# A change to a kernel

A Trainium2 kernel in Tile. Each change is traced through the code before it is run; then its result is given, and at the end why.

## The inputs

From the reference program:

~~~python
D_MODEL = 1024
BATCH = 1
SEQ = 1024
DEPTH = 1
CHUNK = 64
D_MIX = D_MODEL
N_GROUPS = 4
GW = D_MIX // N_GROUPS
HEAD_DIM = 64
N_HEADS_GROUP = GW // HEAD_DIM
ATTN_LEFT_CHUNKS = 8
N_BAND = ATTN_LEFT_CHUNKS + 1
REL_CLIP = 256
ATTN_SCALE = HEAD_DIM ** -0.5
NEG_INF = -1e30
RWKV_W_RANK = 32
RWKV_A_RANK = 32
RWKV_G_RANK = 64
RWKV_GN_EPS = HEAD_DIM * 1e-5
LRU_CONV = 4
LRU_C = 8.0
LRU_BLOCKS = N_HEADS_GROUP
LRU_BLOCK_DIM = GW // LRU_BLOCKS
ATTN_COLS = 3 * GW
HGRN_COLS = 4 * GW
RWKV_COLS = 3 * GW + RWKV_W_RANK + RWKV_A_RANK + RWKV_G_RANK
LRU_COLS = 2 * GW
D_IN = ATTN_COLS + HGRN_COLS + RWKV_COLS + LRU_COLS
MLP_HIDDEN = 4 * D_MODEL
RMS_EPS = 1e-6
kernel_name = 'hybrid_chunk_causal_block'
~~~

The reference program's inputs, by name, type and shape:

~~~text
x: float32 [1, 1024, 1024]
norm_mix_pre: float32 [1, 1024]
norm_mix_post: float32 [1, 1024]
norm_mlp_pre: float32 [1, 1024]
norm_mlp_post: float32 [1, 1024]
w_in: float32 [1, 1024, 3200]
w_out: float32 [1, 1024, 1024]
attn_rel_bias: float32 [1, 4, 513]
hgrn_lb_logits: float32 [1, 256]
hgrn_norm: float32 [1, 256]
rwkv_mu: float32 [1, 896]
rwkv_w0: float32 [1, 256]
rwkv_w2: float32 [1, 32, 256]
rwkv_a0: float32 [1, 256]
rwkv_a2: float32 [1, 32, 256]
rwkv_g2: float32 [1, 64, 256]
rwkv_k_k: float32 [1, 256]
rwkv_k_a: float32 [1, 256]
rwkv_r_k: float32 [1, 4, 64]
rwkv_ln_w: float32 [1, 256]
rwkv_ln_b: float32 [1, 256]
lru_conv_w: float32 [1, 4, 256]
lru_conv_b: float32 [1, 256]
lru_wa: float32 [1, 4, 64, 64]
lru_ba: float32 [1, 256]
lru_wx: float32 [1, 4, 64, 64]
lru_bx: float32 [1, 256]
lru_lambda: float32 [1, 256]
mlp_w1: float32 [1, 1024, 4096]
mlp_w2: float32 [1, 4096, 1024]
~~~

## The kernel

This version passes the check below. Parts that the changes do not touch are left out, as marked.

~~~python
import math
from contextlib import ExitStack
import concourse.bass as bass
import concourse.tile as tile
from concourse import mybir
from concourse._compat import with_exitstack
F32 = mybir.dt.float32
F32R = mybir.dt.float32r
BF16 = mybir.dt.bfloat16
I32 = mybir.dt.int32
AF = mybir.ActivationFunctionType
ALU = mybir.AluOpType
AX = mybir.AxisListType
MULT, ADD, SUB, MAX, MIN = ALU.mult, ALU.add, ALU.subtract, ALU.max, ALU.min
PSUM = bass.MemoryType.PSUM
DRAM = bass.MemoryType.DRAM
P = 128
D = 1024
SEQ = 1024
TH = 512
NK = 8
NHID = 32
NA, NB, NC, ND = 16, 11, 6, 5
NHI, NLO = 8, 9
PB = {"fm": 2, "pa": 2, "py": 1, "pb": 2, "ph": 1}
CH = 64
RMS_EPS = 1e-6
GN_EPS = 64 * 1e-5
GELU_C = math.sqrt(2.0 / math.pi)
DECAY_C = math.exp(-0.5)
PRIO_UP = 200
PRIO_REST = 150
NFILL = 4
NWR, NHL, NHO, NS1, NHL2, NHL3, NHO2, NY, NT = 4, 6, 2, 6, 5, 4, 3, 4, 4
KORD = ((0, 1, 2, 3, 4, 5, 6, 7), (4, 5, 6, 7, 2, 3, 0, 1))
PO0 = (("fm", "fm", "pa", "pa"), ("fm", "fm", "pa", "pa"))
PO1 = (("fm", "fm", "pa", "pa"), ("py", "fm", "pa", "ph"))
GSUM = (1, 5)
ENGR = (1, 1)
ENGB = (0, 1, 1, 0, 0, 0, 0)
GROUPS = (1, 3, 4, 4, 3)
ORDER = ("RALH", "RHAL")
PRIO = {"p1": 130, "R1": 200, "Rs00": 535, "Ah30": 730, "Rs11": 30, "Hq0": 400, "Ah11": 400, "At1": 400,
        "Lg11": 15, "At0": 700, "Lx0": 485, "Hz00": 400, "A0": 30, "Ah01": 400, "Rk11": 85, "Hs10": 30,
        "Hz01": 160, "L0": 30, "Or0": 400, "Ah21": 260, "Ol1": 400, "Or1": 370, "Hs11": 45, "Rn1": 200,
        "Lg00": 60, "st": 400, "Rs10": 60, "Ah10": 100, "Rk31": 415, "Oh0": 200, "Ri1": 535, "Ah20": 60,
        "Rk01": 100}
LEVELS = (32, 16, 8, 4, 2, 1)
VEC = {}
_n = 0
for _name, _w in (("g_pre", 8), ("g_mlp", 8), ("mu", 7), ("w0", 2), ("a0", 2), ("k_k", 2), ("k_a", 2),
                  ("cw", 8), ("cb", 2), ("ba", 2), ("bx", 2)):
    VEC[_name] = _n
    _n += _w
NVEC = _n
W_LO, W_K, W_R, W_V = 2560, 2048, 1792, 2304
H_Q, H_F, H_I, H_G = 768, 1024, 1280, 1536
A_Q, A_K, A_V = 0, 256, 512
L_X, L_G = 2688, 2944
def win_groups():
    fm = [W_LO, W_K, W_K + P, W_R, W_R + P, W_V, W_V + P, H_F, H_F + P, H_Q, H_Q + P]
    out = [(c, P) for c in fm]
    out += [(H_I, 256), (H_G, 256)]
    out += [(c, P) for c in (A_K, A_K + P, A_Q, A_Q + P)]
    out += [(A_V, 256)]
    out += [(c, P) for c in (L_X, L_X + P, L_G, L_G + P)]
    return out
@with_exitstack
def body(ctx: ExitStack, tc: tile.TileContext, A: dict, out: bass.AP, dbg=None, stop_after=None):
    nc = tc.nc
    V, S, G, T = nc.vector, nc.scalar, nc.gpsimd, nc.tensor
    const = ctx.enter_context(tc.tile_pool(name="const", bufs=1))
    dram = ctx.enter_context(tc.tile_pool(name="dram", bufs=1, space=DRAM))
    small = ctx.enter_context(tc.tile_pool(name="small", bufs=2))
    uid = [0]
    sec = ExitStack()
    def at(*key):
        sec.close()
        n = PRIO.get("".join(map(str, key)), 0)
        if n:
            sec.enter_context(tc.high_priority(offset=n))
    def nm(base):
        uid[0] += 1
        return f"{base}_{uid[0]}"
    def bank(name, tag="pa"):
        return psp.tile([P, 512], F32, tag=tag, name=nm(name), bufs=PB[tag])
    def load(name, shape, pool=const):
        t = pool.tile(shape, F32, tag=name, name=name)
        nc.sync.dma_start(t[:], A[name])
        return t
    vecs = const.tile([P, NVEC], F32, tag="vecs", name="vecs")
    ident = const.tile([P, P], F32, tag="ident", name="ident")
    ones = const.tile([P, P], F32, tag="ones", name="ones")
    G.memset(ones[:], 1.0)
    bcol = const.tile([P, 4], F32, tag="bcol", name="bcol")
# ... lines 96 to 99 left out
    warm = const.tile([P, 1], F32, tag="warm", name="warm")
    S.activation(warm[:], bcol[:, 0:1], AF.Sqrt)
    B_EPS, B_LN, B_4EPS, B_GN = (bcol[:, i:i + 1] for i in range(4))
    def vec(name, i=0):
        c = VEC[name] + i
        return vecs[:, c:c + 1]
    consts = {}
    def load_consts():
# ... lines 108 to 111 left out
        lm = ub("lm")[:, 0:6 * CH]
        nc.sync.dma_start(lm, A["lmask"])
        lm8 = keep.tile([P, 6 * CH], mybir.dt.uint8, tag="lm8", name="lm8")
        V.tensor_copy(lm8[:], lm)
        consts["lmask"] = lm8
        om = keep.tile([P, 25], F32, tag="om", name="om")
        V.tensor_scalar(om[:, 0:7], vecs[:, VEC["mu"]:VEC["mu"] + 7], -1.0, 1.0, MULT, ADD)
        V.tensor_scalar(om[:, 9:11], vecs[:, VEC["k_k"]:VEC["k_k"] + 2], -1.0, None, MULT)
        for i, name in ((13, "bx"), (15, "k_k"), (17, "k_a"), (21, "w0"), (23, "a0")):
            V.tensor_scalar(om[:, i:i + 2], vecs[:, VEC[name]:VEC[name] + 2], 0.5, None, MULT)
        V.tensor_scalar(om[:, 19:21], om[:, 17:19], -1.0, 1.0, MULT, ADD)
        consts["om"] = om
    def wraw(src):
        raw = wpool[0].tile([P, 1024], F32, tag="wr", name=nm("wr"), bufs=2)
        nc.sync.dma_start(raw[:], src)
        return raw
    def wload(src, eng=None):
        return wparts(wraw(src), eng)
    def wparts(raw, eng=None):
        wp = wpool[0]
        hi = wp.tile([P, 1024], F32R, tag="wh", name=nm("wh"))
        S.copy(hi[:], raw[:])
        lo = wp.tile([P, 1024], F32R, tag="wl", name=nm("wl"))
        (eng or G).tensor_tensor(lo[:], raw[:], hi[:].bitcast(F32), SUB)
        return hi, lo
    def split(eng_lo, hi, lo, src, scale=None):
        S.copy(hi, src)
        eng_lo.tensor_tensor(lo, src, hi.bitcast(F32), SUB)
    part1 = ctx.enter_context(ExitStack())
    wpool = [part1.enter_context(tc.tile_pool(name="wp", bufs=2))]
    psp_ = ctx.enter_context(ExitStack())
    psp = psp_.enter_context(tc.tile_pool(name="psp", bufs=1, space=PSUM))
    hp = part1.enter_context(tc.tile_pool(name="hp", bufs=8))
    ma = part1.enter_context(tc.tile_pool(name="ma", bufs=2))
    right = ctx.enter_context(ExitStack())
    keep = right.enter_context(tc.tile_pool(name="keep", bufs=1, side="right"))
    mx = right.enter_context(tc.tile_pool(name="mx", bufs=2, side="right"))
    def u(name, dt=F32):
        return ma.tile([P, 512], dt, tag="ua", name=nm(name), bufs=NA)
    def u3(name, w, dt=F32):
        return ma.tile([P, 512 // w, w], dt, tag="ua", name=nm(name), bufs=NA)
    def ub(name, dt=F32):
        return mx.tile([P, 512], dt, tag="ub", name=nm(name), bufs=NB)
    def uc(name, dt=F32):
        return mx.tile([P, 512], dt, tag="uc", name=nm(name), bufs=NC)
    def ud(name, dt=F32):
        return mx.tile([P, 512], dt, tag="ud", name=nm(name), bufs=ND)
    def ud3(name, w, dt=F32):
        return mx.tile([P, 512 // w, w], dt, tag="ud", name=nm(name), bufs=ND)
    def ub3(name, w, dt=F32):
        return mx.tile([P, 512 // w, w], dt, tag="ub", name=nm(name), bufs=NB)
    def w4(name, shape):
        return mx.tile(shape, F32, tag="w4", name=nm(name), bufs=2)
    early = {}
    lastc = keep.tile([P, 7], F32, name="lastc")
    x3c = [keep.tile([P, 3], F32, name=f"x3c{j}") for j in range(2)]
    hlast = [keep.tile([P, 1], F32, name=f"hlast{j}") for j in range(2)]
    kk = [keep.tile([P, SEQ], F32, name=f"kk{j}") for j in range(2)]
    vv = keep.tile([P, NK, 256], F32, name="vv")
    sp8 = keep.tile([P, 4], F32, name="sp8")
    zqs = [keep.tile([P, 4, 2, CH], F32, name=f"zq{i}") for i in range(2)]
    rs_ = [keep.tile([P, 4], F32, name=f"rs{i}") for i in range(2)]
    rb_ = [keep.tile([P, TH], F32, name=f"rb{i}") for i in range(2)]
    Sbds = [keep.tile([P, 2, P], F32, name=f"Sbd{i}") for i in range(2)]
    hS = [keep.tile([P, CH], F32, name=f"hS{j}") for j in range(2)]
    wsrc = {}
    off = 0
    for c, w in win_groups():
        wsrc[c] = [A["win"][off + i] for i in range(w // P)]
        off += w // P
    x1d = dram.tile([SEQ, D], F32, name="x1d")
    mixd = [dram.tile([NK, P, TH], F32, name=f"mixd{i}") for i in range(2)]
    def parts_in(hf, k, h):
        hi = hp.tile([P, TH], F32R, tag="hh", name=nm("hh"), bufs=NHI)
        S.mul(hi[:], h[:], vec("g_pre", k))
        lo = hp.tile([P, TH], F32R, tag="hl", name=nm("hl"), bufs=NLO)
        V.scalar_tensor_tensor(lo[:], h[:], vec("g_pre", k), hi[:].bitcast(F32), MULT, SUB)
        return hi, lo
    def xload(hf, k, tile):
        h = tile([P, TH], F32, name=nm("xT"))
        nc.sync.dma_start(h[:], A["xT"][:, k, hf * TH:(hf + 1) * TH])
        return h
    def inv_rms(pss, rs):
        S.activation(rs[:], pss, AF.Sqrt, bias=B_EPS, scale=1.0 / D)
        V.reciprocal(rs[:], rs[:])
    def spread(hf):
        rb = bank("rb")
        for t in range(4):
            dg = small.tile([P, P], F32, tag="pdg", name=nm("pdg"))
            V.tensor_scalar(dg[:], ident[:], rs_[hf][:, t:t + 1], None, MULT)
            T.matmul(rb[:, t * P:(t + 1) * P], ones[:], dg[:], start=True, stop=True)
        S.copy(rb_[hf][:], rb[:])
    def prep0():
        nc.sync.dma_start(vecs[:], A["vecs"])
        cols = W_LO, W_K
        hs, xs, ws = [], [], []
        for k in range(NK):
            xs.append(xload(0, k, lambda s, d, name: hp.tile(s, d, tag="hl", name=name, bufs=NLO)))
            if k < 2:
                ws.append(wraw(wsrc[cols[k]][0]))
        nc.sync.dma_start(ident[:], A["ident"])
        for k, h in enumerate(xs):
            hs.append(parts_in(0, k, h))
            if k < 2:
                early[cols[k]] = wparts(ws[k], (V, G)[k])
# ... lines 217 to 220 left out
    def stats(hf):
        ss = small.tile([P, 4, 2], F32, tag="prs", name=nm("prs"))
        for t in range(4):
            for n in range(2):
                xt = ub("xsq")
                nc.sync.dma_start(xt[:], A["x"][hf * TH + t * P:hf * TH + (t + 1) * P, n * 512:(n + 1) * 512])
                S.activation(xt[:], xt[:], AF.Square, accum_out=ss[:, t, n:n + 1])
        V.tensor_tensor(rs_[hf][:], ss[:, :, 0], ss[:, :, 1], ADD)
        inv_rms(rs_[hf][:], rs_[hf])
    def prep1():
        hs = []
        for k in range(NK):
            h = xload(1, k, lambda s, d, name: hp.tile(s, d, tag="hl", name=name, bufs=NLO))
            hs.append(parts_in(1, k, h))
        return hs
    done = {}
    def proj_pair(hs, *cols):
        w = [early.pop(c) if c in early else wload(wsrc[c][0]) for c in cols]
        pss = [bank("fm", "fm") for _ in cols]
        for k in range(NK):
            for ps, (wh, wl) in zip(pss, w):
                mm_in(ps, wh, wl, hs, k)
        done.update(zip(cols, pss))
    def mm_in(ps, wh, wl, hs, k):
        hi, lo = hs[k]
        ks = slice(k * P, (k + 1) * P)
        T.matmul(ps[:], wh[:, ks], hi[:], start=(k == 0), stop=False, skip_group_check=True)
        T.matmul(ps[:], wl[:, ks], hi[:], start=False, stop=False, skip_group_check=True)
        T.matmul(ps[:], wh[:, ks], lo[:], start=False, stop=(k == NK - 1), skip_group_check=True)
    def proj_fm(hs, col):
        if col in done:
            return done.pop(col)
        wh, wl = wload(wsrc[col][0])
        ps = bank("fm", "fm")
        for k in range(NK):
            mm_in(ps, wh, wl, hs, k)
        return ps
    def proj_tm(hs, col):
        pss = [bank("tm", "fm") for _ in range(2)]
        for i, src in enumerate(wsrc[col]):
            wh, wl = wload(src)
            for t in range(4):
                tsl = slice(t * P, (t + 1) * P)
                o = pss[t // 2][:, 256 * (t % 2):256 * (t % 2) + 256]
                for kk in range(4):
                    k = i * 4 + kk
                    hi, lo = hs[k]
                    cs = slice(kk * 256, (kk + 1) * 256)
                    last = k == NK - 1
                    T.matmul(o, hi[:, tsl], wh[:, cs], start=(k == 0 and t % 2 == 0), stop=False, skip_group_check=True)
                    T.matmul(o, lo[:, tsl], wh[:, cs], start=False, stop=False, skip_group_check=True)
                    T.matmul(o, hi[:, tsl], wl[:, cs], start=False, stop=last, skip_group_check=True)
        return [pss[t // 2][:, 256 * (t % 2):256 * (t % 2) + 256] for t in range(4)]
    def mask(i):
        return consts["masks"][:, i * P:(i + 1) * P]
    def c3(ap, t=CH):
        return ap.rearrange("p (c t) -> p c t", t=t)
    rw_state = {}
    def rwkv_shift(hf, ps, j, name):
        om = consts["om"]
        pc = u("pcs")
        V.tensor_tensor(pc[:], ps[:], rb_[hf][:], MULT)
        tmp = u("shtmp")
        S.activation(tmp[:], pc[:], AF.Identity, scale=om[:, j:j + 1])
        xs = u(name)
        V.scalar_tensor_tensor(xs[:, 1:TH], pc[:, 0:TH - 1], vec("mu", j), tmp[:, 1:TH], MULT, ADD)
        if hf == 0:
            V.tensor_copy(xs[:, 0:1], tmp[:, 0:1])
            V.tensor_copy(lastc[:, j:j + 1], pc[:, TH - 1:TH])
        else:
            V.scalar_tensor_tensor(xs[:, 0:1], lastc[:, j:j + 1], vec("mu", j), tmp[:, 0:1], MULT, ADD)
        return xs
    def rwkv(hf, hs):
# ... lines 294 to 298 left out
        S.activation(lot[0:32, :], xlo[0:32, :], AF.Tanh)
        S.copy(lot[32:64, :], xlo[32:64, :])
        S.activation(lot[64:128, :], xlo[64:128, :], AF.Tanh, scale=0.5)
        G.tensor_scalar(lot[64:128, :], lot[64:128, :], 0.5, 0.5, MULT, ADD)
        al, be, kt, rt, vt = [], [], [], [], []
        pbon = bank("pbon")
        lam = small.tile([P, 2, 8], F32, tag="lam", name=nm("lam"))
        for j in range(2):
# ... lines 307 to 309 left out
            sg = u("sg")
            S.activation(sg[:], pw[:], AF.Tanh, scale=0.5, bias=om[:, 21 + j:22 + j])
            V.tensor_scalar(sg[:], sg[:], 0.5, 0.5, MULT, ADD)
            pa = bank("pa")
# ... lines 314 to 318 left out
            E = u("E")
# ... lines 320 to 338 left out
            n2 = small.tile([P, 8], F32, tag="n2", name=nm("n2"))
# ... lines 340 to 372 left out
        bon = small.tile([P, 16], F32, tag="bon", name=nm("bon"))
        S.copy(bon[:], pbon[:, 0:16])
        def prod(lh, rh, uu, p, name):
            ps = bank(name)
            for i in range(2):
                for j in range(2):
                    q = i * 2 + j
                    tsl = slice((2 * uu + i) * P, (2 * uu + i + 1) * P)
                    T.matmul(ps[:, q * P:(q + 1) * P], lh[j][64 * p:64 * p + 64, tsl],
                             rh[j][64 * p:64 * p + 64, tsl], start=True, stop=True)
            return ps[:].rearrange("p (n t) -> p n t", t=P)
# ... lines 384 to 396 left out
        d1 = dram.tile([64, 32, 32], F32, tag="d1", name=nm("d1"), bufs=2)
        d2 = dram.tile([2, 64, 32, 32], F32, tag="d2", name=nm("d2"), bufs=2)
# ... lines 399 to 404 left out
        X = u3("X", 16)
# ... lines 406 to 422 left out
        XT = w4("XT", [P, 16, CH])
# ... lines 424 to 453 left out
        st = small.tile([P, 16, 6], F32, tag="st", name=nm("st"), bufs=1)
        mv = small.tile([P, 16, 2], F32, tag="mv", name=nm("mv"), bufs=1)
        for uu in range(2):
            for i in range(2):
# ... lines 458 to 479 left out
                Rs = mx.tile([P, 256], F32, tag="Rs", name=nm("Rs"), bufs=2)
                Us = mx.tile([P, 256], F32, tag="Us", name=nm("Us"), bufs=2)
# ... lines 482 to 491 left out
                for cc in range(2):
# ... lines 493 to 496 left out
                    if Sbd is not None:
# ... lines 498 to 502 left out
                        SL = mx.tile([P, 2, P], F32, tag="SL", name=nm("SL"), bufs=1)
# ... lines 504 to 539 left out
        rstd = small.tile([P, 16], F32, tag="grs", name=nm("grs"), bufs=1)
# ... lines 541 to 565 left out
        to_mix(ysb, hf, 4, u, "pa")
    def to_mix(y, hf, f0, tile2k, ptag):
        for j in range(2):
            pm = bank("pm", ptag)
            for t in range(4):
                T.transpose(pm[:, t * P:(t + 1) * P], y[t // 2][:, t % 2, j * P:(j + 1) * P], ident[:])
            m = tile2k("mx")
            S.copy(m[:], pm[:])
            nc.sync.dma_start(mixd[hf][f0 + j], m[:])
    def hgrn(hf, hs):
# ... lines 576 to 578 left out
        kp = mx.tile([P, 2, 512], F32, tag="kp", name=nm("kp"), bufs=1)
# ... lines 580 to 587 left out
        for j in range(2):
            f, key = fs[j], kp[:, j, :]
            lf = ub("lf")
            V.scalar_tensor_tensor(lf[:], f[:], 0.0, key, MIN, SUB)
            V.tensor_tensor(key, lf[:], f[:], SUB)
            S.activation(key, key, AF.Exp, bias=B_LN)
            cum = f
            V.tensor_tensor_scan(cum[:], consts["cmask"][:], lf[:], 0.0, MULT, ADD)
            fq.append((key, cum))
        at("Hq", hf)
        for j in range(2):
# ... lines 599 to 601 left out
            q2 = ub("q2")
            S.activation(q2[:], q[:], AF.Tanh, scale=0.5)
            V.scalar_tensor_tensor(q2[:], q2[:], 1.0, q[:], ADD, MULT)
            fq[j] = (*fq[j], q2)
        at("Hv", hf)
        iv = [ub3("iv", P) for _ in range(2)]
        gg = [ub3("gg", P) for _ in range(2)]
        pi = proj_tm(hs, H_I)
        for t in range(4):
            for j in range(2):
                S.mul(iv[j][:, t, :], pi[t][:, j * P:(j + 1) * P], rs_[hf][:, t:t + 1])
        pg = proj_tm(hs, H_G)
        for t in range(4):
            th = ub("th")
            g = th[:, 256:512]
            S.mul(g, pg[t], rs_[hf][:, t:t + 1])
            S.activation(th[:, 0:256], g, AF.Tanh, scale=0.5)
            for j in range(2):
                js = slice(j * P, (j + 1) * P)
                V.scalar_tensor_tensor(gg[j][:, t, :], th[:, js], 1.0, g[:, js], ADD, MULT)
        for j in range(2):
            key, cum, q2 = fq[j]
            at("Hz", j, hf)
            G.tensor_tensor(gg[j][:], gg[j][:],
                            consts["hnorm"][:, j * P:(j + 1) * P].unsqueeze(1).to_broadcast([P, 4, P]), MULT)
            att = [ub3("att", P) for _ in range(2)]
            for p in range(2):
                G.memset(att[p][:], 0.0)
            for li, h in enumerate(LEVELS):
# ... lines 631 to 633 left out
                if h > 1:
                    c4 = v4(cum[:])
                    ref = c4[:, :, 0, h - 1:h].to_broadcast([P, TH // (2 * h), h])
                    G.tensor_tensor(z4[:, :, 1, :], c4[:, :, 1, :], ref, SUB)
                    G.tensor_tensor(z4[:, :, 0, :], ref, c4[:, :, 0, :], SUB)
                    S.activation(z[:], z[:], AF.Exp)
                    V.tensor_tensor(z4[:, :, 0, :], z4[:, :, 0, :], v4(key)[:, :, 0, :], MULT)
                else:
                    G.tensor_tensor(z4[:, :, 1, :], v4(cum[:])[:, :, 1, :], v4(cum[:])[:, :, 0, :], SUB)
                    S.activation(z4[:, :, 1, :], z4[:, :, 1, :], AF.Exp)
                    G.tensor_copy(z4[:, :, 0, :], v4(key)[:, :, 0, :])
                zq = zqs[li % 2]
# ... lines 646 to 652 left out
                for p in range(2):
                    V.copy_predicated(att[p][:].rearrange("p t (b two h) -> p t b two h", two=2, h=h)[:, :, :, 1, :],
                                      lmask[:, li * CH:(li + 1) * CH].rearrange("p (b h) -> p b h", h=h).unsqueeze(1)
                                      .to_broadcast([P, 4, CH // h, h]),
                                      pz[:].rearrange("p (t c b h) -> p t c b h", t=4, c=2, h=h)[:, :, p])
            dq = ub("dq")
# ... lines 659 to 662 left out
            dots = small.tile([P, 4, 2], F32, tag="dots", name=nm("dots"))
            S.copy(dots[:], pdt[:, 0:8].rearrange("p (t h) -> p t h", h=2))
            at("Hs", j, hf)
            qe = ub("qe")
            S.activation(qe[:], cum[:], AF.Exp)
            lamz = small.tile([P, 8], F32, tag="lamz", name=nm("lamz"))
            qe3, c38 = c3(qe[:]), c3(cum[:])
            S.copy(lamz[:], qe3[:, :, CH - 1])
            V.tensor_tensor(qe[:], qe[:], q2[:], MULT)
            ke = ub("ke")
            G.tensor_tensor(c3(ke[:]), c38[:, :, CH - 1:CH].to_broadcast([P, 8, CH]), c38, SUB)
            S.activation(ke[:], ke[:], AF.Exp)
            V.tensor_tensor(ke[:], ke[:], key, MULT)
            pke = bank("pke", "ph")
            for t in range(4):
                T.transpose(pke[:, t * P:(t + 1) * P], ke[:, t * P:(t + 1) * P], ident[:])
            ket = ub3("ket", P)
            S.copy(ket[:], pke[:].rearrange("p (t f) -> p t f", f=P))
            sall = ub3("sall", CH)
            for cc in range(2):
                pin = bank("pin", "ph")
                r = slice(64 * cc, 64 * cc + 64)
                for t in range(4):
                    for p in range(2):
                        ps_ = slice(64 * p, 64 * p + 64)
                        T.matmul(pin[ps_, t * CH:(t + 1) * CH], ket[r, t, ps_], iv[j][r, t, ps_], start=True, stop=True)
                S.copy(sall[:, cc::2, :], pin[:, 0:256].rearrange("p (t v) -> p t v", v=CH))
            for c in range(8):
                if c or hf:
                    prev = hS[j][:] if c == 0 else sall[:, c - 1, :]
                    V.scalar_tensor_tensor(sall[:, c, :], prev, lamz[:, c:c + 1], sall[:, c, :], MULT, ADD)
            o = ub3("o", P)
            for p in range(2):
                po = bank("po", "ph")
                r = slice(64 * p, 64 * p + 64)
                for t in range(4):
                    T.matmul(po[:, t * CH:(t + 1) * CH], att[p][:, t, :], iv[j][:, t, r], start=(t == 0), stop=False,
                             skip_group_check=True)
                for c in range(8):
                    st_ = hS[j][r, :] if c == 0 else sall[r, c - 1, :]
                    if c == 0 and hf == 0:
                        continue
                    t, cc = c // 2, c % 2
                    T.matmul(po[64 * cc:64 * cc + 64, t * CH:(t + 1) * CH], qe[r, c * CH:(c + 1) * CH], st_,
                             start=False, stop=True, skip_group_check=True)
                G.tensor_tensor(o[:, :, r], iv[j][:, :, r], dots[:, :, p:p + 1].to_broadcast([P, 4, CH]), MULT)
                V.tensor_tensor(o[:, :, r], po[:, 0:256].rearrange("p (t v) -> p t v", v=CH), o[:, :, r], ADD)
            G.tensor_copy(hS[j][:], sall[:, 7, :])
            sq = ub("osq")
            S.activation(sq[:].rearrange("p (t f) -> p t f", f=P), o[:], AF.Square)
            ms = small.tile([P, 8], F32, tag="hms", name=nm("hms"))
            V.tensor_reduce(ms[:], sq[:].rearrange("p (n v) -> p n v", v=CH), AX.X, ADD)
            S.activation(ms[:], ms[:], AF.Sqrt, bias=B_4EPS, scale=4.0 / CH)
            V.reciprocal(ms[:], ms[:])
            o3 = o[:].rearrange("p t (h v) -> p (t h) v", v=CH)
            V.tensor_tensor(o3, o3, ms[:].unsqueeze(2).to_broadcast([P, 8, CH]), MULT)
            V.tensor_tensor(o[:], o[:], gg[j][:], MULT)
            if dbg:
                dbg(f"yb{hf}{j}", o)
            pm = bank("pm", "ph")
            for t in range(4):
                T.transpose(pm[:, t * P:(t + 1) * P], o[:, t, :], ident[:])
            m = ub("mx")
            S.copy(m[:], pm[:])
            nc.sync.dma_start(mixd[hf][2 + j], m[:])
    def attention(hf, hs):
        t0 = hf * TH
        at("Ap", hf)
        qs = []
        for j in range(2):
            pk = proj_fm(hs, A_K + j * P)
            V.tensor_tensor(kk[j][:, t0:t0 + TH], pk[:], rb_[hf][:], MULT)
            pq = proj_fm(hs, A_Q + j * P)
            q = ud("q")
            V.scalar_tensor_tensor(q[:], pq[:], 0.125, rb_[hf][:], MULT, MULT)
            qs.append(q)
        pv = proj_tm(hs, A_V)
        for t in range(4):
            S.mul(vv[:, 4 * hf + t, :], pv[t], rs_[hf][:, t:t + 1])
        ya = [ud3("ya", 256) for _ in range(2)]
        for h in range(4):
            j, p = h // 2, h % 2
            at("Ah", h, hf)
            r = slice(64 * p, 64 * p + 64)
            hsl = slice(64 * h, 64 * h + 64)
            bias = mx.tile([P, 640], F32, tag="bias", name=nm("bias"), bufs=1)
            nc.sync.dma_start(bias[:], A["abias"][h])
            for t in range(4):
                b = 4 * hf + t
                nk = min(640, P * (b + 1))
                k0 = P * (b + 1) - nk
                w = 320 if nk == 640 else nk
                qsl = slice(t * P, (t + 1) * P)
                sc = mx.tile([P, 640], F32, tag="sc", name=nm("sc"), bufs=2)
                stat = small.tile([P, 4], F32, tag="stat", name=nm("stat"), bufs=4)
                for pi in range(nk // w):
                    ps = bank("psc", "pb")
                    ksl = slice(k0 + pi * w, k0 + (pi + 1) * w)
                    T.matmul(ps[:, 0:w], qs[j][r, qsl], kk[j][r, ksl], start=True, stop=True)
                    V.tensor_tensor_reduce(
                        sc[:, pi * w:(pi + 1) * w], ps[:, 0:w],
                        bias[:, 640 - nk + pi * w:640 - nk + (pi + 1) * w],
                        scale=-1.0, scalar=3.0e38 if pi == 0 else stat[:, 0:1], op0=ADD, op1=MIN,
                        accum_out=stat[:, pi:pi + 1])
                nmx = stat[:, nk // w - 1:nk // w]
                S.activation(sc[:, 0:nk], sc[:, 0:nk], AF.Exp, scale=-1.0, bias=nmx, accum_out=stat[:, 2:3])
                V.reciprocal(stat[:, 3:4], stat[:, 2:3])
                nkb = nk // P
                pt = mx.tile([P, 5, P], F32, tag="pt", name=nm("pt"), bufs=2)
                for g0 in range(0, nkb, 3):
                    g1 = min(nkb, g0 + 3)
                    ptp = bank("ptp", "pb")
                    for kb in range(g0, g1):
                        T.transpose(ptp[:, (kb - g0) * P:(kb - g0 + 1) * P], sc[:, kb * P:(kb + 1) * P], ident[:])
                    src = ptp[:, 0:(g1 - g0) * P].rearrange("p (n q) -> p n q", q=P)
                    if g0 == 0:
                        S.copy(pt[:, g0:g1, :], src)
                    else:
                        V.tensor_copy(pt[:, g0:g1, :], src)
                pav = bank("pav", "pb")
                for kb in range(nkb):
                    T.matmul(pav[:, 0:CH], pt[:, kb, :], vv[:, k0 // P + kb, hsl], start=(kb == 0), stop=(kb == nkb - 1))
                V.tensor_scalar(ya[t // 2][:, t % 2, hsl], pav[:, 0:CH], stat[:, 3:4], None, MULT)
        at("At", hf)
        if dbg:
            dbg(f"ya{hf}0", ya[0])
            dbg(f"ya{hf}1", ya[1])
        to_mix(ya, hf, 0, ud, "pb")
    def lru_setup():
        lam = consts["lam"][:]
        w = [keep.tile([P, 2], F32, name=f"lw{i}") for i in range(4)]
        S.activation(w[0][:], lam, AF.Abs)
        S.activation(w[0][:], w[0][:], AF.Exp, scale=-1.0)
        V.tensor_scalar(w[1][:], w[0][:], 2.0, None, ADD)
        V.reciprocal(w[1][:], w[1][:])
        V.tensor_tensor(w[0][:], w[0][:], w[1][:], MULT)
        V.tensor_tensor(w[1][:], w[0][:], w[0][:], MULT)
        V.memset(w[2][:], 1.0 / 17)
        for n in (15, 13, 11, 9, 7, 5, 3, 1):
            V.tensor_tensor(w[2][:], w[2][:], w[1][:], MULT)
            V.tensor_scalar(w[2][:], w[2][:], 1.0 / n, None, ADD)
        V.tensor_tensor(w[2][:], w[2][:], w[0][:], MULT)
        V.tensor_scalar(w[3][:], lam, -1.0, 0.0, MULT, MAX)
        V.tensor_scalar(w[2][:], w[2][:], 8.0, None, MULT)
        V.scalar_tensor_tensor(sp8[:, 0:2], w[3][:], 4.0, w[2][:], MULT, ADD)
        V.tensor_scalar(sp8[:, 2:4], sp8[:, 0:2], -1.0, None, MULT)
    def lru(hf, hs):
        om = consts["om"]
        at("Lx", hf)
        st = []
        cvp = mx.tile([P, 2, TH], F32, tag="cvp", name=nm("cvp"), bufs=1)
        for j in range(2):
            px = uc("lx")
            V.tensor_tensor(px[:], proj_fm(hs, L_X + j * P)[:], rb_[hf][:], MULT)
            cv = cvp[:, j, :]
            S.activation(cv, px[:], AF.Identity, scale=vec("cw", 6 + j), bias=vec("cb", j))
            for i in (2, 1, 0):
                sh = 3 - i
# ... lines 821 to 826 left out
            for i in range(2):
# ... lines 828 to 830 left out
                if i == 0:
                    e = uc("le")
                    V.tensor_scalar(e[:], pg[:], vec("ba", j), 0.0, ADD, MIN)
                    S.activation(e[:], e[:], AF.Exp)
                    S.activation(g[:], pg[:], AF.Abs, bias=vec("ba", j))
                    S.activation(g[:], g[:], AF.Tanh, scale=0.5)
                    V.scalar_tensor_tensor(g[:], g[:], 1.0, e[:], ADD, MULT)
                else:
                    S.activation(g[:], pg[:], AF.Tanh, scale=0.5, bias=om[:, 13 + j:14 + j])
                pgs.append(g)
            gr, gi = pgs
            V.scalar_tensor_tensor(gi[:], gi[:], 1.0, cv, ADD, MULT)
            th = uc("lth")
            S.activation(th[:], gr[:], AF.Tanh, scale=sp8[:, j:j + 1])
            a = gr
            S.activation(a[:], gr[:], AF.Exp, scale=sp8[:, 2 + j:3 + j])
            S.activation(cv, a[:], AF.Square)
            V.scalar_tensor_tensor(cv, cv, 1.0, th[:], ADD, MULT)
            st.append((a, gi, cv))
        S.activation(cvp[:], cvp[:], AF.Sqrt, scale=0.25)
        for j in range(2):
            a, gi, sq = st[j]
            V.tensor_tensor(gi[:], gi[:], sq, MULT)
            V.tensor_tensor_scan(sq, a[:], gi[:], 0.0 if hf == 0 else hlast[j][:], MULT, ADD)
            if hf == 0:
                G.tensor_copy(hlast[j][:], sq[:, TH - 1:TH])
        for j in range(2):
# ... lines 858 to 866 left out
            V.scalar_tensor_tensor(hh, hh, 0.5, w[:], MULT, MULT)
            if dbg:
                dbg(f"yd{hf}{j}", cvp[:, j:j + 1, :])
            nc.sync.dma_start(mixd[hf][6 + j], hh)
    gm = []
    def out_load(hf, land=None):
        mhl = {}
        for k in KORD[hf]:
            m = land[k] if land else hp.tile([P, TH], F32, tag="hl", name=nm("mraw"), bufs=NLO)
            nc.sync.dma_start(m[:], mixd[hf][k])
            hi = hp.tile([P, TH], F32R, tag="hh", name=nm("mh"), bufs=NHI)
            lo = hp.tile([P, TH], F32R, tag="hl", name=nm("ml"), bufs=NLO)
            split(V, hi[:], lo[:], m[:])
            mhl[k] = (hi, lo)
        return mhl
    def out_mm(hf, mhl):
        if hf == 0:
            for n in range(2):
                gm.append(u("gpost"))
                nc.sync.dma_start(gm[n][:], A["gpost"][:, n * 512:(n + 1) * 512])
        ss = small.tile([P, 4, 2], F32, tag="oss", name=nm("oss"))
        ys = {}
        for n in range(2):
            pss = [bank("po", tag) for tag in (PO1 if n else PO0)[hf]]
            for k2 in KORD[hf][::2]:
                k2 //= 2
                wh, wl = wload(A["wout"][n, k2], V if hf else G)
                for t in range(4):
                    for c in range(2):
# ... lines 896 to 898 left out
                        cs = slice(c * 512, (c + 1) * 512)
                        T.matmul(pss[t][:], hi[:, tsl], wh[:, cs], start=(k == KORD[hf][0]), stop=False)
                        T.matmul(pss[t][:], hi[:, tsl], wl[:, cs], start=False, stop=False)
                        T.matmul(pss[t][:], lo[:, tsl], wh[:, cs], start=False, stop=(k == KORD[hf][-1]))
            for t in range(4):
                y = u("yo")
                S.activation(y[:], pss[t][:], AF.Square, accum_out=ss[:, t, n:n + 1])
                V.tensor_copy(y[:], pss[t][:])
                ys[t, n] = y
        return ys, ss
    def residual(hf, ys, ss):
        rs = small.tile([P, 4], F32, tag="ors", name=nm("ors"))
        V.tensor_tensor(rs[:], ss[:, :, 0], ss[:, :, 1], ADD)
        inv_rms(rs[:], rs)
        s2 = small.tile([P, 4, 2], F32, tag="oss", name=nm("oss"))
        xs = {}
        for t in range(4):
            for n in (1, 0):
                xt = u("xres")
                nc.sync.dma_start(xt[:], A["x"][hf * TH + t * P:hf * TH + (t + 1) * P, n * 512:(n + 1) * 512])
                xs[t, n] = xt
        for t in range(4):
            r = slice(hf * TH + t * P, hf * TH + (t + 1) * P)
            for n in (1, 0):
# ... lines 923 to 925 left out
                V.scalar_tensor_tensor(y[:], y[:], rs[:, t:t + 1], gm[n][:], MULT, MULT)
                (V if n else G).tensor_tensor(y[:], y[:], xt[:], ADD)
                nc.sync.dma_start(x1d[r, ns], y[:])
                S.activation(xt[:], y[:], AF.Square, accum_out=s2[:, t, n:n + 1])
        r2 = small.tile([P, 4], F32, tag="mrs", name=nm("mrs"))
        V.tensor_tensor(r2[:], s2[:, :, 0], s2[:, :, 1], ADD)
        inv_rms(r2[:], r2)
        for t in range(4):
            for n in range(2):
                y = ys[t, n]
                if n:
                    V.tensor_scalar(y[:], y[:], r2[:, t:t + 1], None, MULT)
                else:
                    S.mul(y[:], y[:], r2[:, t:t + 1])
    def part2():
        right.close()
        pw1 = ctx.enter_context(tc.tile_pool(name="pw1", bufs=1, side="right", reuse_waits="tile"))
        ctx2 = ctx.enter_context(ExitStack())
        pb0 = ctx2.enter_context(tc.tile_pool(name="pb0", bufs=1, side="right", reuse_waits="tile"))
        raw0_ = ctx2.enter_context(ExitStack())
        praw0 = raw0_.enter_context(tc.tile_pool(name="praw0", bufs=1, side="right", reuse_waits="tile"))
        raw0 = [praw0.tile([P, TH], F32, name=f"raw0{k}") for k in range(NK)]
        B1 = [(pb0.tile([P, TH], F32R, name=f"b1h{k}"), pb0.tile([P, TH], F32R, name=f"b1l{k}")) for k in range(NK)]
        def raw(name):
            return pw1.tile([P, 1024], F32, tag="wr", name=nm(name), bufs=NWR)
        nhl = [0]
        hl2 = []
        def hl(name):
            nhl[0] += 1
            if hl2 and nhl[0] % (NHL + hl2[-1][1]) >= NHL:
                t = hl2[-1][0].tile([P, 2, 512], F32R, tag="hl2", name=nm(name), bufs=hl2[-1][1])
            else:
                t = pw1.tile([P, 2, 512], F32R, tag="hl", name=nm(name), bufs=NHL)
            return t
        def parts(src, name, eng):
            t = hl(name)
            S.copy(t[:, 0, :], src)
            eng.tensor_tensor(t[:, 1, :], src, t[:, 0, :].bitcast(F32), SUB)
            return t[:, 0, :], t[:, 1, :]
        hd = [dram.tile([2, P, SEQ], F32, name=f"hd{p}") for p in range(NHID // 2)]
        def mm1(ps, w, b, start, stop):
            wh, wl = w
            for k in range(4):
                ks = slice(k * P, (k + 1) * P)
                bh, bl = b[k]
                T.matmul(ps[:], wh[:, ks], bh[:], start=(start and k == 0), stop=False, skip_group_check=True)
                T.matmul(ps[:], wh[:, ks], bl[:], start=False, stop=False, skip_group_check=True)
                T.matmul(ps[:], wl[:, ks], bh[:], start=False, stop=(stop and k == 3), skip_group_check=True)
        def relu2(dst, src):
            S.activation(dst, src, AF.Relu)
            S.activation(dst, dst, AF.Square)
        def ho(name):
            return pw1.tile([P, 512], F32, tag="ho", name=nm(name), bufs=NHO)
        def put(p, i, j, h):
            nc.sync.dma_start(hd[p][i, :, j * 512:(j + 1) * 512], h[:])
        def w1load(c):
            r = raw("w1")
            nc.sync.dma_start(r[:], A["w1"][c])
            return r
        def up_first(p):
            r0 = w1load(2 * p)
            w = [parts(r0[:, i * 512:(i + 1) * 512], "w11", G) for i in range(2)]
            a = bankm("pa_")
            mm1(a, w[0], B1[0:4], True, True)
            s1 = pw1.tile([P, 512], F32, tag="s1", name=nm("s1"), bufs=NS1)
            S.copy(s1[:], a[:])
            return r0, a, s1, w[1]
        def up_c11(p, a, w):
            mm1(a, w, B1[4:8], False, True)
            h = ho("ho")
            S.activation(h[:], a[:], AF.Relu)
            V.scalar_tensor_tensor(h[:], a[:], 0.0, h[:], MAX, MULT)
            put(p, 0, 0, h)
        def up_rest(p, r0, a, s1, w12):
# ... lines 1000 to 1008 left out
            s5 = psc.tile([P, 512], F32, tag="s5", name=nm("s5"), bufs=2)
# ... lines 1010 to 1014 left out
            s6 = psc.tile([P, 512], F32, tag="s6", name=nm("s6"), bufs=2)
# ... lines 1016 to 1032 left out
            for j, z in enumerate((d, s5)):
                h = psc.tile([P, 512], F32, tag="ho2", name=nm("ho"), bufs=NHO2)
# ... lines 1035 to 1045 left out
        def h2t(ys, k, newbank):
            ps = newbank("h2")
            for t in range(4):
                T.transpose(ps[:, t * P:(t + 1) * P], ys[t, k // 4][:, (k % 4) * P:(k % 4 + 1) * P], ident[:])
            return ps
# ... lines 1051 to 1062 left out
        ps2 = ctx.enter_context(tc.tile_pool(name="ps2", bufs=1, space=PSUM, reuse_waits="tile"))
        def bankm(name):
            return ps2.tile([P, 512], F32, tag="m", name=nm(name), bufs=8)
        fst = []
        def fill(n):
            for p in range(0, n, 2):
                q = range(p, min(p + 2, n))
                for p in q:
                    fst.append(up_first(p))
                for p in q:
                    up_c11(p, fst[p][1], fst[p][3])
# ... lines 1074 to 1077 left out
        pb1 = pb1_.enter_context(tc.tile_pool(name="pb1", bufs=1, reuse_waits="tile"))
        Bt = [[(pb1.tile([P, TH], F32R, name=f"bt{i}h{k}"), pb1.tile([P, TH], F32R, name=f"bt{i}l{k}"))
# ... lines 1080 to 1082 left out
        praw1 = raw1_.enter_context(tc.tile_pool(name="praw1", bufs=1, reuse_waits="tile"))
        raw1 = [praw1.tile([P, TH], F32, name=f"raw1{k}") for k in range(NK)]
        def bsplit(i, k, src, eng):
            split(eng, Bt[i][k][0][:], Bt[i][k][1][:], src)
        gens = [up_rest(p, *fst[p]) for p in range(2)]
# ... lines 1088 to 1115 left out
        psc = pb1_.enter_context(tc.tile_pool(name="psc", bufs=1, reuse_waits="tile"))
# ... lines 1117 to 1128 left out
        p2t, p2h, p2r, p2a = (ctx.enter_context(tc.tile_pool(name=f"p2{x}", bufs=1, reuse_waits="tile"))
                              for x in "thra")
        hl2.append((p2h, NHL2))
        acc = [[p2a.tile([P, 512], F32, name=f"acc{i}{t}") for t in range(4)] for i in range(7)]
        nraw = [0]
        def raw2(name):
            i = nraw[0] // 4 % (NY + 1)
            nraw[0] += 1
            if i == 0:
                return raw(name)
            return p2r.tile([P, 1024], F32, tag="wr2", name=nm(name), bufs=4 * NY)
        def tsum(name):
            return p2t.tile([P, 512], F32, tag="ts", name=nm(name), bufs=NT)
        def load4(p):
            a0, a1, b0, b1 = (raw2(n) for n in ("ha", "ha", "wb", "wb"))
            nc.sync.dma_start(a0[:], hd[p][0])
            nc.sync.dma_start(a1[:], hd[p][1])
            nc.sync.dma_start(b0[:], A["w2"][2 * p])
            nc.sync.dma_start(b1[:], A["w2"][2 * p + 1])
            lo, hi = slice(0, 512), slice(512, 1024)
            return dict(A11=a0[:, lo], A21=a0[:, hi], A12=a1[:, lo], A22=a1[:, hi],
                        B11=b0[:, lo], B12=b0[:, hi], B21=b1[:, lo], B22=b1[:, hi])
        def mm2(o, x, y, t, start, stop):
            (ah, al), (bh, bl) = x, y
            tsl = slice(t * P, (t + 1) * P)
            T.matmul(o[:], ah[:, tsl], bh, start=start, stop=False, skip_group_check=True)
            T.matmul(o[:], ah[:, tsl], bl, start=False, stop=False, skip_group_check=True)
            T.matmul(o[:], al[:, tsl], bh, start=False, stop=stop, skip_group_check=True)
# ... lines 1157 to 1177 left out
        BLOCKS = ((), (), (("A12", "A12", "A21", SUB),), (("B21", "B21", "B12", SUB),),
# ... lines 1179 to 1181 left out
        OPERANDS = (("A11", "B11"), ("A12", "B21"), ("A12", "B22"), ("A22", "B21"), ("A21", "B12"), ("A21", "B12"),
                    ("A11", "B11"))
        SUMS = ((), ((1, 0, 1),), ((2, 0, 2),), ((3, 3, 5),), (), ((5, 5, 0), (0, 5, 4)), ((4, 6, 0), (5, 5, 6)))
        CIJ = ((1, 2), (3, 4))
        def rest_load(p):
            q = load4(p)
            m = raw("gmlp")
            nc.sync.dma_start(m[:], A["gmlp"])
            gm.append(m)
            b = [[parts(q[f"B{k + 1}{j + 1}"], "b2", (V, G)[ENGR[0]]) for k in range(2)] for j in range(2)]
            a = [[parts(q[f"A{i + 1}{k + 1}"], "a2", (V, G)[ENGR[1]]) for k in range(2)] for i in range(2)]
            return b, a
        def rest(b, a):
            for i in range(2):
                for t in range(4):
                    r = slice((4 * i + t) * P, (4 * i + t + 1) * P)
                    ss = small.tile([P, 4], F32, tag="fss", name=nm("fss"), bufs=4)
                    xt = p2r.tile([P, 1024], F32, tag="wr2", name=nm("x1r"), bufs=4 * NY)
# ... lines 1200 to 1225 left out
    def early_by(n):
        return tc.high_priority(offset=n) if n else ExitStack()
    for hf in range(2):
# ... lines 1229 to 1258 left out
    tiles = []
# ... lines 1260 to 1277 left out
    same = s_ // CH == t_ // CH
# ... lines 1279 to 1315 left out
def kernel(**inputs):
    import concourse.bacc as bacc
    from concourse.bass_utils import run_bass_kernel_spmd
    a = pack(inputs)
    nc = bacc.Bacc("TRN2", target_bir_lowering=False, num_devices=1)
    aps = {k: nc.dram_tensor(f"in_{k}_dram", v.shape, mybir.dt.from_np(v.dtype), kind="ExternalInput").ap()
           for k, v in a.items()}
    o = nc.dram_tensor("out_0_dram", (SEQ, D), F32, kind="ExternalOutput").ap()
    with tile.TileContext(nc) as tc:
        body(tc, aps, o)
    r = run_bass_kernel_spmd(nc, [{f"in_{k}_dram": v for k, v in a.items()}], core_ids=[0])
    return r.results[0]["out_0_dram"].reshape(1, SEQ, D)
~~~

## The check

Each version is built for the chip and then run in the instruction-level simulator with its race detector on. The run must end, and the outputs must be finite and agree with the reference within bounds. A version can fail by a data race, a semaphore race, a deadlock, NaN or inf, wrong values, a read of memory that it has not written, or a refusal by the build. The simulator fills memory that was never written with NaN and refuses most reads of bytes that still belong to an earlier tile. Tile gives a tile its slot at its first write; tiles of one tag take their slots in the order in which the code first writes them, while other ready work may be reordered; a deadlock over slots is found when the kernel is built.

## Change 1, to the kernel above

~~~diff
--- before.py
+++ after.py
@@ -20,8 +20,8 @@
 TH = 512
 NK = 8
 NHID = 32
-NA, NB, NC, ND = 16, 11, 6, 5
-NHI, NLO = 8, 9
+NA, NB, NC, ND = 16, 11, 6, 4
+NHI, NLO = 8, 8
 PB = {"fm": 2, "pa": 2, "py": 1, "pb": 2, "ph": 1}
 CH = 64
 RMS_EPS = 1e-6
@@ -739,55 +739,69 @@
         pv = proj_tm(hs, A_V)
         for t in range(4):
             S.mul(vv[:, 4 * hf + t, :], pv[t], rs_[hf][:, t:t + 1])
-        ya = [ud3("ya", 256) for _ in range(2)]
-        for h in range(4):
-            j, p = h // 2, h % 2
-            at("Ah", h, hf)
-            r = slice(64 * p, 64 * p + 64)
-            hsl = slice(64 * h, 64 * h + 64)
-            bias = mx.tile([P, 640], F32, tag="bias", name=nm("bias"), bufs=1)
-            nc.sync.dma_start(bias[:], A["abias"][h])
+        for j in range(2):
+            bias = mx.tile([P, 2, 640], F32, tag="bias", name=nm("bias"), bufs=1)
+            yT = ud("yT")
             for t in range(4):
+                at("Ah", 2 * j + t // 2, hf)
+                if t == 0:
+                    for p in range(2):
+                        nc.sync.dma_start(bias[:, p, :], A["abias"][2 * j + p])
                 b = 4 * hf + t
                 nk = min(640, P * (b + 1))
                 k0 = P * (b + 1) - nk
                 w = 320 if nk == 640 else nk
                 qsl = slice(t * P, (t + 1) * P)
-                sc = mx.tile([P, 640], F32, tag="sc", name=nm("sc"), bufs=2)
-                stat = small.tile([P, 4], F32, tag="stat", name=nm("stat"), bufs=4)
+                scs = [mx.tile([P, 640], F32, tag="sc", name=nm("sc"), bufs=2) for _ in range(2)]
+                stat2 = small.tile([P, 2, 4], F32, tag="stat", name=nm("stat"), bufs=2)
                 for pi in range(nk // w):
-                    ps = bank("psc", "pb")
+                    pss = [bank("psc", "pb") for _ in range(2)]
                     ksl = slice(k0 + pi * w, k0 + (pi + 1) * w)
-                    T.matmul(ps[:, 0:w], qs[j][r, qsl], kk[j][r, ksl], start=True, stop=True)
-                    V.tensor_tensor_reduce(
-                        sc[:, pi * w:(pi + 1) * w], ps[:, 0:w],
-                        bias[:, 640 - nk + pi * w:640 - nk + (pi + 1) * w],
-                        scale=-1.0, scalar=3.0e38 if pi == 0 else stat[:, 0:1], op0=ADD, op1=MIN,
-                        accum_out=stat[:, pi:pi + 1])
-                nmx = stat[:, nk // w - 1:nk // w]
-                S.activation(sc[:, 0:nk], sc[:, 0:nk], AF.Exp, scale=-1.0, bias=nmx, accum_out=stat[:, 2:3])
-                V.reciprocal(stat[:, 3:4], stat[:, 2:3])
+                    for p in range(2):
+                        r = slice(64 * p, 64 * p + 64)
+                        T.matmul(pss[p][:, 0:w], qs[j][r, qsl], kk[j][r, ksl], start=True, stop=True)
+                    for p in range(2):
+                        stat = stat2[:, p, :]
+                        V.tensor_tensor_reduce(
+                            scs[p][:, pi * w:(pi + 1) * w], pss[p][:, 0:w],
+                            bias[:, p, 640 - nk + pi * w:640 - nk + (pi + 1) * w],
+                            scale=-1.0, scalar=3.0e38 if pi == 0 else stat[:, 0:1], op0=ADD, op1=MIN,
+                            accum_out=stat[:, pi:pi + 1])
                 nkb = nk // P
-                pt = mx.tile([P, 5, P], F32, tag="pt", name=nm("pt"), bufs=2)
-                for g0 in range(0, nkb, 3):
-                    g1 = min(nkb, g0 + 3)
-                    ptp = bank("ptp", "pb")
-                    for kb in range(g0, g1):
-                        T.transpose(ptp[:, (kb - g0) * P:(kb - g0 + 1) * P], sc[:, kb * P:(kb + 1) * P], ident[:])
-                    src = ptp[:, 0:(g1 - g0) * P].rearrange("p (n q) -> p n q", q=P)
-                    if g0 == 0:
-                        S.copy(pt[:, g0:g1, :], src)
-                    else:
-                        V.tensor_copy(pt[:, g0:g1, :], src)
+                pts = []
+                for p in range(2):
+                    sc, stat = scs[p], stat2[:, p, :]
+                    nmx = stat[:, nk // w - 1:nk // w]
+                    S.activation(sc[:, 0:nk], sc[:, 0:nk], AF.Exp, scale=-1.0, bias=nmx, accum_out=stat[:, 2:3])
+                    pt = mx.tile([P, 5, P], F32, tag="pt", name=nm("pt"), bufs=2)
+                    for g0 in range(0, nkb, 3):
+                        g1 = min(nkb, g0 + 3)
+                        ptp = bank("ptp", "pb")
+                        for kb in range(g0, g1):
+                            T.transpose(ptp[:, (kb - g0) * P:(kb - g0 + 1) * P], sc[:, kb * P:(kb + 1) * P], ident[:])
+                        src = ptp[:, 0:(g1 - g0) * P].rearrange("p (n q) -> p n q", q=P)
+                        if g0 == 0:
+                            S.copy(pt[:, g0:g1, :], src)
+                        else:
+                            V.tensor_copy(pt[:, g0:g1, :], src)
+                    pts.append(pt)
+                V.reciprocal(stat2[:, :, 3], stat2[:, :, 2])
+                rn = mx.tile([P, P], F32, tag="rn", name=nm("rn"), bufs=2)
+                S.copy(rn[:].rearrange("p (n d) -> p n d", d=CH), stat2[:, :, 3:4].to_broadcast([P, 2, CH]))
                 pav = bank("pav", "pb")
+                T.transpose(pav[:, P:2 * P], rn[:], ident[:])
                 for kb in range(nkb):
-                    T.matmul(pav[:, 0:CH], pt[:, kb, :], vv[:, k0 // P + kb, hsl], start=(kb == 0), stop=(kb == nkb - 1))
-                V.tensor_scalar(ya[t // 2][:, t % 2, hsl], pav[:, 0:CH], stat[:, 3:4], None, MULT)
-        at("At", hf)
-        if dbg:
-            dbg(f"ya{hf}0", ya[0])
-            dbg(f"ya{hf}1", ya[1])
-        to_mix(ya, hf, 0, ud, "pb")
+                    for p in range(2):
+                        r = slice(64 * p, 64 * p + 64)
+                        hsl = slice(64 * (2 * j + p), 64 * (2 * j + p) + 64)
+                        T.matmul(pav[r, 0:P], vv[:, k0 // P + kb, hsl], pts[p][:, kb, :], start=(kb == 0),
+                                 stop=(kb == nkb - 1), skip_group_check=True)
+                S.copy(rn[:], pav[:, P:2 * P])
+                V.tensor_tensor(yT[:, qsl], pav[:, 0:P], rn[:], MULT)
+            at("At", hf)
+            if dbg:
+                dbg(f"ya{hf}{j}", yT)
+            nc.sync.dma_start(mixd[hf][j], yT[:])
     def lru_setup():
         lam = consts["lam"][:]
         w = [keep.tile([P, 2], F32, name=f"lw{i}") for i in range(4)]
~~~

### Trace

1. The diff, in order.
 - Constants: `ND` goes from 5 to 4 (tag "ud" in `mx`) and `NLO` from 9 to 8 (tag "hl" in `hp`). `NHI` stays 8.
 - `attention`, allocation: `ya` (two "ud" tiles) goes; one `yT` [P,512] "ud" per `j` comes. `bias` becomes [P,2,640], bufs 1.
 - `attention`, scores: two `sc` and two "pb" banks per step; `stat2` [P,2,4], bufs 2.
 - `attention`, softmax tail: two `pt` are live together; the reciprocal is done once on `stat2[:, :, 3]`; there is a new `rn` [P,P], bufs 2.
 - `attention`, output: `pav` holds transposed reciprocals in columns 128:256 and feature-major output in 0:128; the `to_mix` call goes, and `yT` is sent to `mixd[hf][j]`.

2. `NLO` first. Who uses tag "hl" of `hp`? `prep0` loads x through `lambda s, d, name: hp.tile(s, d, tag="hl", name=name, bufs=NLO)`. `parts_in` allocates `lo = hp.tile([P, TH], F32R, tag="hl", ..., bufs=NLO)`. `out_load` takes `mraw` (without `land`) and `ml` from it, and `prep1` takes both its x tile and its `lo`. All are 2048 bytes per partition, in one pool under one tag.

3. Hand run of `prep0`.
 - The first loop runs k = 0..7, and each trip calls `xload`, whose `nc.sync.dma_start(h[:], ...)` is the first write of the tile. xT0 takes slot 0, xT1 slot 1, and so on to xT7 in slot 7. All eight slots are then held.
 - The second loop starts at k = 0: `S.mul(hi[:], h[:], ...)` writes an "hh" tile, of which there are 8, so it has a slot.
 - Next comes `V.scalar_tensor_tensor(lo[:], h[:], vec("g_pre", k), hi[:].bitcast(F32), MULT, SUB)`. It is the first write of lo0, the ninth "hl" tile, so it needs a slot now.

4. Can any of the eight be free at that point? xT0 is read by the `S.mul` and by this same `scalar_tensor_tensor`, so its release follows the instruction that is waiting for the slot. xT1 is read by `parts_in(0, 1, ...)`, whose own `lo` is the tenth "hl" tile. Tiles of one tag are first written in code order, so lo1 cannot go ahead of lo0. The same holds for xT2 to xT7: each has its last reader in the instruction that writes lo2 to lo7. No slot is released before lo0 is written, and lo0 is not written before a slot is released.

5. Was the old count exactly enough? With 9 slots, lo0 takes slot 8 and xT0 is then released. lo1 takes slot 0 and xT1 is released, and so on to lo7 in slot 6. The peak was 8 + 1 = 9, so the constant had no slack.

6. Could the part of `prep0` left out (its last four lines) change this? Those lines follow the second loop's printed body, and the eight loads and the `parts_in` call are printed. Nothing after them in code order can release an xT before its printed reader. Could reordering move the eighth load after lo0? The tag's first writes follow code order, so xT7 goes before lo0. The cycle stands on every schedule.

7. The same test in `prep1`: x and `lo` alternate. At k = 7, lo0..lo6 are kept in `hs` for the projections (7 slots) and xT7 is the eighth. lo7 needs a ninth, while xT7's last read is the write of lo7. That is a second cycle. In `out_load` with `land` unset, the eighth trip has 7 `ml` kept in `mhl`, one `mraw` and one new `ml`, which is 9 again.

8. `ND` = 4: is "ud" short? One half writes q0 and q1, then yT0 and yT1, which makes 4. In the next half each new tile waits for the matmuls that read an old q or for the DMA of an old yT. None of these waits points back at itself.

9. "pb" banks, 2 slots, with nk = 128 (t = 0, hf = 0).
 - The two `psc` fill both, each released by its own `tensor_tensor_reduce`. `ptp` for p = 0 takes the first and `ptp` for p = 1 the second, and `pav` takes the one freed by the copy of p = 0.
 - For nk = 640, two trips of `pi` reuse the pair after the reductions. Each p then takes two `ptp` (blocks 0..2 and 3..4), each evacuated by its own copy. `pav` comes last, so no cycle forms.
 - `pt` has 2 slots for two live tiles, and the next t waits for this t's matmuls. `sc` has two for two.

10. `pav` contents.
 - `rn[q, 64p + d]` is the reciprocal for query q and head p, so the transpose gives partition 64p + d, column q.
 - The matmul takes `vv[:, .., hsl]` as a stationary operand of 128 keys × 64 and `pts[p][:, kb, :]` as 128 keys × 128 queries, so the output is 64 × 128 at partitions 64p.
 - Does `start` at kb = 0 damage the transpose in columns 128:256? The Trainium skill's PSUM page says `first_mm` clears bits and leaves data, over the bank and the quadrants written. The transposed data stays and receives no accumulation. p = 0 writes quadrants 0 and 1 and p = 1 quadrants 2 and 3, so the two open groups do not clear each other.

11. Operands: `V.tensor_tensor(yT[:, qsl], pav[:, 0:P], rn[:], MULT)` has a single PSUM input. `S.copy(rn[:], pav[:, P:2 * P])` overwrites `rn` after the transpose has read it, which tile tracking orders. `stat2[:, :, 2]` is written by both `accum_out`s before the reciprocal. `yT` is complete after t = 3, before its DMA. Feature row 64p + d of `mixd[hf][j]` matches the former layout.

12. Space per partition: `bias` adds 2560 bytes and `rn` 2 × 512 = 1024. "ud" and "hl" each give back 2048. The sum of these four falls by 512 bytes.

13. Weighing: the rewritten attention traces as consistent, the riskiest new access there being the shared `pav` bank. The reduction of `NLO` closes a slot cycle at the first `parts_in` of the kernel, independent of timing, with further ones in `prep1` and `out_load`. A slot cycle is found when the kernel is built, before any value exists. The forecast is a deadlock over the "hl" slots.

Verdict before the run: it deadlocks (chance of passing: 3 in 100).

### Result

The version deadlocked.

~~~text
DeadlockException: Deadlock detected!
Tile wh_69_370 (needed by I-371, InstTensorCopy from kernel.py::133) is waiting for a slot of tag 'wh' of pool 'wp' (bufs=2); all of that tag's slots are held by wh_13_140, wh_17_148.
Tile hl_12_138 (needed by I-139, InstTensorScalarPtr from kernel.py::188) is waiting for a slot of tag 'hl' of pool 'hp' (bufs=8); all of that tag's slots are held by xT_10_133, xT_1_115, xT_3_119, xT_5_123, xT_6_125, xT_7_127, xT_8_129, xT_9_131.
Tile wr_89_472 (needed by I-473, InstDMACopy from kernel.py::126) is waiting for a slot of tag 'wr' of pool 'wp' (bufs=2); all of that tag's slots are held by wr_68_368, wr_75_413.
Tile bias_312_1787 (needed by I-1789, InstDMACopy from kernel.py::749) is waiting for a slot of tag 'bias' of pool 'mx' (bufs=1); all of that tag's slots are held by bias_264_1642.
Tile pdg_236_1391 (needed by I-1392, InstTensorScalarPtr from kernel.py::201) is waiting for a slot of tag 'pdg' of pool 'small' (bufs=2); all of that tag's slots are held by pdg_234_1385, pdg_235_1388.
If the tiles on a line above must be live at the same time, raise bufs= for their tag or give some of them another tag.
  line 1338, in kernel: with tile.TileContext(nc) as tc:
~~~

## Trying a fix

Steps 3 and 4 found it: hl_12_138 is lo0, needed by I-139, and the eight xT tiles hold every slot that `NLO = 8` allows. This repair restores nine "hl" slots, which also serves `prep1` and `out_load`; `ND = 3` pays for the bytes.

~~~diff
--- before.py
+++ after.py
@@ -21,6 +21,6 @@
 NK = 8
 NHID = 32
-NA, NB, NC, ND = 16, 11, 6, 4
-NHI, NLO = 8, 8
+NA, NB, NC, ND = 16, 11, 6, 3
+NHI, NLO = 8, 9
 PB = {"fm": 2, "pa": 2, "py": 1, "pb": 2, "ph": 1}
 CH = 64
~~~

With nine slots lo0 has a place and each xT is then released in turn. The new risk is three "ud" slots: yT1 follows q0, whose last matmul stands earlier in the code, and later tiles wait likewise on finished reads or DMAs. Against the passing kernel, "ud" frees 4096 bytes while `bias` and `rn` take 3584, so space should fit. A fault in the rewritten attention could still appear, but its banks trace clean. Chance of passing: 84 in 100.

The patched version passed the check.

The pass confirms that nine "hl" slots clear the build and that the rewritten attention gives right values; the patched version was not run on a chip. The patch cures the fault for the check. It gives up the lowered `NLO` and one more "ud" slot. No run tested `NLO = 9` with `ND = 4`, so the need for `ND = 3` is not proven. Nine slots are not the only possible repair: giving the x tiles another tag would take away the need for the ninth "hl" slot in `prep0` and `prep1`. That is unrun, and `out_load` without `land` would still count nine.

## Why change 1 failed

The check's own text decides the case: a tile takes its slot at its first write, and tiles of one tag are first written in code order. An instruction that both takes a new slot and reads an old tile for the last time needs one slot beyond those already held. Before the change `NLO` = 9 gave the same `prep0` lines that slot. The waits on the other tags are likely knock-on.

On a chip. The build stops while the instructions are being ordered, so no program exists and nothing reaches a chip.

The trace in hindsight. Steps 3 and 4 decided it, and step 5's recount agrees with the run. Step 6 touched the left-out end of `prep0` but rested on the printed loops before it. Step 7's further cycles in `prep1` and `out_load` were not run; the patched version has 9 slots for both. The first build stopped before the new attention could be judged. The patched version keeps the shared `pav` bank and `yT`, and its pass supports steps 9 to 11 in the simulator. It sets `ND` to 3, so step 8's count for 4 was not run; three slots are enough. Step 12's fall of 512 bytes over `bias`, `rn`, "ud" and "hl" applies to the patched version too, since the 2048 bytes returned to "hl" are taken from "ud".

To carry over. When a change lowers `bufs` of a tag, look for each instruction that first writes a new tile of the tag and is also the last reader of an old one, or comes before that reader. Count every tile of the tag that is still held there, inputs and kept outputs alike, plus the new one.
